# A change to a kernel

A Trainium2 kernel in Tile for eight cores. Each change is traced through the code before it is run; then its result is given, and at the end why.

## The inputs

From the reference program:

~~~python
D_MODEL = 1024
BATCH = 1
SEQ = 1024
DEPTH = 1
CHUNK = 64
D_MIX = D_MODEL
POOL_W = D_MIX // 2
POOL_WINDOWS = (2, 4, 8, 16)
N_POOL = len(POOL_WINDOWS)
POOL_GROUP = POOL_W // N_POOL
ATT_W = D_MIX - POOL_W
N_HEADS = 8
HEAD_DIM = ATT_W // N_HEADS
LEFT_CHUNKS = 8
BAND = (LEFT_CHUNKS + 1) * CHUNK
MAX_REL = 128
N_REL = 2 * MAX_REL + 1
D_FF = 2816
CONV_K = 3
PLE_DIM = 256
IN_COLS = POOL_W + 3 * ATT_W
EPS = 1e-6
kernel_name = "hybrid_pool_chunkattn_convffn_ple"
_drawn_inputs = setup_float32
def setup_float32(seed: int = 0) -> dict:
    key = jax.random.key(0)
    ks = jax.random.split(key, 20)
    f32 = jnp.float32
    nrm = lambda k, shape, s: (jax.random.normal(k, shape, f32) * s).astype(f32)
    return {
        "x": nrm(ks[0], (BATCH, SEQ, D_MODEL), 1.0),
        "p": nrm(ks[1], (DEPTH, BATCH, SEQ, PLE_DIM), 1.0),
        "norm_mix_g": 1.0 + nrm(ks[2], (DEPTH, D_MODEL), 0.02),
        "w_in": nrm(ks[3], (DEPTH, D_MODEL, IN_COLS), D_MODEL ** -0.5),
        "pool_w": nrm(ks[4], (DEPTH, N_POOL, POOL_GROUP, POOL_GROUP), POOL_GROUP ** -0.5),
        "pool_b": nrm(ks[5], (DEPTH, POOL_W), 0.01),
        "pool_scale": 1.0 + nrm(ks[6], (DEPTH, POOL_W), 0.1),
        "rel_bias": nrm(ks[7], (DEPTH, N_HEADS, N_REL), 0.5),
        "w_out": nrm(ks[8], (DEPTH, D_MIX, D_MODEL), 0.5 * D_MIX ** -0.5),
        "norm_ffn_g": 1.0 + nrm(ks[9], (DEPTH, D_MODEL), 0.02),
        "w_up": nrm(ks[10], (DEPTH, D_MODEL, 2 * D_FF), D_MODEL ** -0.5),
        "conv_w": nrm(ks[11], (DEPTH, CONV_K, D_FF), CONV_K ** -0.5),
        "conv_b": nrm(ks[12], (DEPTH, D_FF), 0.01),
        "w_down": nrm(ks[13], (DEPTH, D_FF, D_MODEL), 0.5 * D_FF ** -0.5),
        "norm_ple_g": 1.0 + nrm(ks[14], (DEPTH, D_MODEL), 0.02),
        "w_ple_gate": nrm(ks[15], (DEPTH, D_MODEL, D_MODEL), D_MODEL ** -0.5),
        "b_ple_gate": nrm(ks[16], (DEPTH, D_MODEL), 0.01),
        "w_ple": nrm(ks[17], (DEPTH, PLE_DIM, D_MODEL), 0.5 * PLE_DIM ** -0.5),
        "final_g": 1.0 + nrm(ks[18], (D_MODEL,), 0.02),
    }
def setup_float32(seed=0):
    import zlib
    import numpy as np
    out = dict(_drawn_inputs(seed))
    spreads = {}
    factors = {'norm_mix_g': 8.0,
     'pool_b': 42.288,
     'rel_bias': 3.711,
     'norm_ffn_g': 6.795,
     'conv_b': 39.396,
     'norm_ple_g': 64.0,
     'b_ple_gate': 64.0,
     'final_g': 8.423,
     'p': 2.801,
     'w_ple_gate': 4.211,
     'w_ple': 2.81}
    for name, (base, spread) in spreads.items():
        noise = np.random.default_rng([zlib.crc32(name.encode()), seed]).standard_normal(out[name].shape)
        drawn = base * np.exp(spread * noise) if base else spread * noise
        out[name] = __import__('jax').numpy.asarray(drawn.astype(out[name].dtype))
    for name, factor in factors.items():
        out[name] = (out[name] * factor).astype(out[name].dtype)
    return out
def setup_inputs():
    return {k: jnp.asarray(v).astype(jnp.bfloat16) for k, v in setup_float32(0).items()}
~~~

## The kernel

This version passes the check below.

~~~python
import numpy as np
import ml_dtypes
import concourse.bass as bass
import concourse.tile as tile
from concourse import mybir
from concourse.replica_groups import get_cc_xor_peer_info
BF = mybir.dt.bfloat16
FP = mybir.dt.float16
F32 = mybir.dt.float32
I32 = mybir.dt.int32
ACT = mybir.ActivationFunctionType
ALU = mybir.AluOpType
AX = mybir.AxisListType
EPS = 1e-6
SYNC = mybir.DependencyInfo(mybir.DependencyClass.Sync, mybir.DependencyReason.DATA)
NEG = -1e30
WINDOWS = (2, 4, 8, 16)
def input_shard_spec():
    c8 = ("core_a", "core_b", "hbm")
    return {
        "rel_bias": (None, c8, None),
    }
def _pool_tables():
    tab = np.zeros((8, 128, 3, 128), np.float32)
    tp = np.arange(128)[:, None]
    t = np.arange(128)[None, :]
    for r in range(8):
        win = WINDOWS[r // 2]
        inside = (tp <= t) & (tp > t - win)
        eye = (tp == t).astype(np.float32)
        tab[r, :, 0] = inside / win - eye
        tab[r, :, 1] = ((tp - 128) > t - win) / win
        tab[r, :, 2] = inside / np.minimum(t + 1, win) - eye
    return tab.reshape(8, 128, 384).astype(ml_dtypes.bfloat16)
def _consts():
    c = np.zeros((128, 3, 128), np.float32)
    c[:, 0] = np.eye(128)
    c[:, 1] = np.eye(128)[::-1]
    c[:, 2] = 1.0
    return c.reshape(128, 384).astype(ml_dtypes.bfloat16)
def _aug():
    a = np.zeros((4, 1024), np.float32)
    half = (np.arange(1024) % 128) >= 64
    a[0] = 1.0
    a[1] = np.where(half, -60000.0, 0.0)
    a[2] = 1.0
    a[3] = np.where(half, 0.0, 60000.0)
    return a.astype(np.float16)
def kernel(tc, ins, outs):
    nc = tc.nc
    out = outs[0]
    tab_d = nc.inline_tensor(_pool_tables(), name="pool_tab")
    const_d = nc.inline_tensor(_consts(), name="const_tab")
    aug_d = nc.inline_tensor(_aug(), name="aug_tab")
    ext_d = nc.dram_tensor("ext_bias", [1, 512], BF)
    pid = nc.sync.partition_id()
    me = bass.ds(pid, 1)
    pid2 = nc.scalar.partition_id()
    DMA = nc.sync.dma_start
    DMA2 = nc.scalar.dma_start
    DMA3 = nc.gpsimd.dma_start
    with (
        tc.sbuf_pool(name="sb", bufs=1) as sb,
        tc.sbuf_pool(name="w2", bufs=2) as w2,
        tc.psum_pool(name="pp", bufs=1) as pp,
    ):
        n_ps = [0]
        def ps(shape, dt=F32):
            n_ps[0] += 1
            return pp.tile(shape, dt, name=f"ps{n_ps[0]}", tag="ps", bufs=4)
        def psS(shape, dt=F32):
            n_ps[0] += 1
            return pp.tile(shape, dt, name=f"psS{n_ps[0]}", tag="S", bufs=2)
        big = sb.tile([128, 8192], BF, name="big")
        bigv = big[:].rearrange("p (h k r i) -> p h k r i", h=2, r=8, k=8)
        xs = sb.tile([128, 2, 8, 64], BF, name="xs")
        rB = sb.tile([128, 2, 8, 64], F32, name="rB")
        r2B = sb.tile([128, 8, 64], F32, name="r2B")
        rX = sb.tile([128, 8], F32, name="rX")
        rs_own = sb.tile([128, 2, 64], F32, name="rs_own")
        msend = [sb.tile([128, 8, 64], BF, name=f"msend{h}") for h in range(2)]
        mrecv = [sb.tile([128, 8, 64], BF, name=f"mrecv{h}") for h in range(2)]
        hn = [sb.tile([128, 8, 64], BF, name=f"hn{h}") for h in range(2)]
        gsend = [[sb.tile([128, 8, 64], BF, name=f"gsend{h}{j}") for j in range(3)] for h in range(2)]
        grecv = [[sb.tile([128, 8, 64], BF, name=f"grecv{h}{j}") for j in range(3)] for h in range(2)]
        Wc = sb.tile([128, 8, 1024], BF, name="Wc")
        FN = (128, 128, 128)
        FB = ([0, 2, 5, 8, 11, 13, 16, 19], [1, 3, 6, 9, 12, 14, 17, 20], [None, 4, 7, 10, None, 15, 18, 21])
        shared = [big[:], Wc[:], rB[:], r2B[:], rX[:]] + [m[:] for m in mrecv] + [g[:] for hh in grecv for g in hh]
        with (
            tc.collective(replica_groups=[list(range(8))], shared_outs=shared, sems=28) as cc,
            tc.manual_schedule(),
        ):
            sems = list(cc.sems)
            si = 0
            def after(dma, ins):
                tc.add_manual_dep(dma.ins, ins.ins.name, SYNC, reason="load_order")
                return dma
            def send_all(dst, src, pat):
                nonlocal si
                n = cc.remote_dma_broadcast_einops(dst, src, remote_sem=sems[si], repeat=pat)
                cc.wait_inc(sems[si], n, acquire=[dst])
                si += 1
            def a2a(dst, src):
                nonlocal si
                n = cc.remote_dma_broadcast_einops(dst, src, remote_sem=sems[si], rearrange="R p S i -> S p R i")
                cc.wait_inc(sems[si], n, acquire=[dst])
                si += 1
            def rsqrt(dst, src, x, t):
                nc.vector.tensor_scalar(x, src, 1.0 / 1024, EPS, ALU.mult, ALU.add)
                nc.vector.tensor_scalar(dst.bitcast(I32), x.bitcast(I32), -0.5, float(0x5F3759DF), ALU.mult, ALU.add)
                for _ in range(2):
                    nc.vector.scalar_tensor_tensor(t, dst, -0.5, dst, ALU.mult, ALU.mult)
                    nc.vector.tensor_tensor(t, t, x, ALU.mult)
                    nc.vector.scalar_tensor_tensor(dst, t, 1.5, dst, ALU.add, ALU.mult)
            C3 = 0.375**0.5
            def rsqrt3(dst, src, x, t, between=None):
                nc.vector.tensor_scalar(x, src, 1.0 / 1024, EPS, ALU.mult, ALU.add)
                nc.vector.tensor_scalar(dst.bitcast(I32), x.bitcast(I32), -0.5, float(0x5F3759DF), ALU.mult, ALU.add)
                nc.vector.scalar_tensor_tensor(t, dst, C3, dst, ALU.mult, ALU.mult)
                nc.vector.tensor_tensor(t, t, x, ALU.mult)
                if between is not None:
                    between()
                nc.vector.scalar_tensor_tensor(t, t, -10.0 / 3.0 * C3, t, ALU.add, ALU.mult)
                return nc.vector.scalar_tensor_tensor(dst, t, 1.875, dst, ALU.add, ALU.mult)
            def bc(col, n=64):
                return col.unsqueeze(2).to_broadcast([128, col.shape[-1], n])
            warm = sb.tile([128, 2], F32, name="warm")
            nc.vector.memset(warm[:], 0.0)
            wz = w2.tile([128, 640], BF, name="wz", tag="PT", bufs=4)
            nc.vector.memset(wz[:], 0.0)
            nc.scalar.activation(warm[:, 0:1], warm[:, 1:2], ACT.Exp)
            QT = sb.tile([128, 1024], FP, name="QT")
            KTn = sb.tile([128, 1024], FP, name="KTn")
            KTf = sb.tile([128, 1024], FP, name="KTf", tag="ktf")
            sc = sb.tile([128, 1], BF, name="sc")
            nc.gpsimd.memset(sc[:], 1.0)
            nc.vector.memset(QT[64:128, :], 0.0)
            nc.vector.memset(KTf[64:128, :], 0.0)
            nc.vector.memset(KTn[64:128, :], 0.0)
            def warm_pe(n):
                z = ps([128, 512])
                for _ in range(n):
                    nc.tensor.matmul(z[:], lhsT=wz[:, 0:128], rhs=wz[:, 0:512], start=True, stop=True)
            DMA3(ext_d[0:1, 0:128], ins["rel_bias"][0, :, 129:257])
            rb = ins["rel_bias"][0, :, 256:257]
            DMA3(ext_d[0:1, 128:256].unsqueeze(2), bass.AP(tensor=rb.tensor, offset=rb.offset, ap=[[1, 1], [0, 128], [1, 1]]))
            cst = sb.tile([128, 384], BF, name="cst")
            DMA2(cst[:], const_d[:])
            ident, anti, ones = cst[:, 0:128], cst[:, 128:256], cst[:, 256:384]
            x_own = sb.tile([128, 1024], BF, name="x_own", tag="x_own")
            xv = ins["x"][0].rearrange("(h r t) d -> h r t d", h=2, r=8)
            DMA(x_own[0:64, :], xv[0, me].rearrange("o t d -> (o t) d"))
            DMA2(x_own[64:128, :], xv[1, bass.ds(pid2, 1)].rearrange("o t d -> (o t) d"))
            prm = sb.tile([8, 128], BF, name="prm")
            DMA2(prm[:], ins["norm_mix_g"].rearrange("o (k c) -> (o k) c", c=128))
            prmc = sb.tile([32, 128], BF, name="prmc")
            cvr = sb.tile([4, 384], BF, name="cvr")
            wqk = sb.tile([128, 8, 128], BF, name="wqk", tag="wqk")
            wvu = sb.tile([128, 8, 64], BF, name="wvu")
            wi = ins["w_in"][0].rearrange("(k p) c -> p k c", p=128)
            def load_in(dst, base, eng=DMA, p=pid):
                return eng(dst, wi[:, :, bass.ds(p * 64 + base, 64)])
            load_in(wqk[:, :, 0:64], 512)
            load_in(wqk[:, :, 64:128], 1024)
            load_in(wvu[:], 1536)
            wug = sb.tile([128, 8, 128], BF, name="wug")
            pwo = sb.tile([128, 64], BF, name="pwo")
            wqkf = sb.tile([128, 8, 128], FP, name="wqkf", tag="wqkf")
            wvuf = sb.tile([128, 8, 128], FP, name="wvuf", tag="wvuf")
            ltab = sb.tile([128, 3, 128], BF, name="ltab")
            H = sb.tile([128, 2, 128], BF, name="H")
            rsrc = ins["rel_bias"][0, :, 1:2]
            hsrc = ext_d[0:1, 0:256]
            DMA(H[:, 1, :], bass.AP(tensor=rsrc.tensor, offset=rsrc.offset, ap=[[1, 128], [1, 128]]))
            DMA(H[:, 0, :], bass.AP(tensor=hsrc.tensor, offset=0, ap=[[1, 128], [1, 128]]))
            gts = sb.tile([128, 3, 1032], BF, name="gts")
            DMA3(QT[64:66, :], aug_d[0:2, :])
            DMA3(KTf[64:66, :], aug_d[2:4, :])
            DMA3(sc[64:65, 0:1], ins["rel_bias"][0, :, 256:257])
            nc.gpsimd.memset(gts[:, :, 0:8], 0.0)
            for i, n in enumerate(["norm_ffn_g", "norm_ple_g"]):
                DMA3(prmc[8 * i : 8 * i + 8, :], ins[n].rearrange("o (k c) -> (o k) c", c=128))
            DMA3(prmc[16:24, :], ins["final_g"].rearrange("(k c) -> k c", c=128))
            identf = sb.tile([128, 128], F32, name="identf", tag="identf")
            nc.vector.tensor_copy(identf[:], ident)
            warm_pe(8)
            xT = ps([128, 8, 128], BF)
            for k in range(8):
                nc.tensor.transpose(xT[:, k, :], x_own[:, 128 * k : 128 * k + 128], ident)
            sqx = w2.tile([128, 1024], BF, name="sqx", tag="ct")
            ss = sb.tile([128, 2], F32, name="ss")
            nc.scalar.activation(sqx[:, 0:512], x_own[:, 0:512], ACT.Square, accum_out=ss[:, 0:1])
            nc.vector.scalar_tensor_tensor(sqx[:, 512:1024], x_own[:, 512:1024], 1.0, x_own[:, 512:1024], ALU.mult, ALU.mult, accum_out=ss[:, 1:2])
            for q in range(2):
                c = slice(4 * q, 4 * q + 4)
                wx = nc.vector.tensor_copy(xs[:, 0, c], xT[:, c, 0:64])
                send_all(bigv[:, 0, c], xs[:, 0, c], "R p k i -> S p k R i")
            rst1 = sb.tile([128, 1], F32, name="rst1")
            rsx1 = sb.tile([128, 1], F32, name="rsx1")
            rstd1 = sb.tile([128, 1], F32, name="rstd1")
            rstt1 = sb.tile([128, 1], F32, name="rstt1")
            prmT = sb.tile([128, 64], F32, name="prmT")
            gmix = prmT[:, 0:8]
            gffn, gple, gfin = prmT[:, 16:24], prmT[:, 24:32], prmT[:, 32:40]
            tpg = ps([128, 64], BF)
            nc.tensor.transpose(tpg[:, 0:8], prm[:], ident[0:8, 0:8])
            warm_pe(9)
            nc.scalar.copy(prmT[:, 0:8], tpg[:, 0:8])
            for k in range(5):
                nc.scalar.activation(wqkf[:, k, :], wqk[:, k, :], ACT.Copy, scale=gmix[:, k : k + 1])
            nc.vector.tensor_tensor(rst1[:], ss[:, 0:1], ss[:, 1:2], ALU.add)
            rsqrt(rstd1[:], rst1[:], rsx1[:], rstt1[:])
            send_all(rX[:], rstd1[:], "R p i -> S p (R i)")
            rsb = sb.tile([128, 128], F32, name="rsb", tag="rsb")
            nc.vector.tensor_copy(rsb[:], rstd1[:].to_broadcast([128, 128]))
            prs = ps([128, 128])
            nc.tensor.transpose(prs[:], rsb[:], identf[:])
            nc.vector.tensor_copy(rs_own[:].rearrange("p h i -> p (h i)"), prs[:])
            nc.scalar.copy(xs[:, 1], xT[:, :, 64:128])
            send_all(rB[:, 0], rs_own[:, 0], "R p i -> S p R i")
            send_all(bigv[:, 1], xs[:, 1], "R p k i -> S p k R i")
            send_all(rB[:, 1], rs_own[:, 1], "R p i -> S p R i")
            nc.vector.tensor_tensor(wqkf[:, 5:8, :], wqk[:, 5:8, :], bc(gmix[:, 5:8], 128), ALU.mult)
            wf = nc.vector.tensor_tensor(wvuf[:, :, 64:128], wvu[:], bc(gmix), ALU.mult)
            nc.vector.tensor_scalar(QT[64:66, :], QT[64:66, :], sc[64:66, 0:1], None, ALU.mult)
            nc.gpsimd.memset(H[0:64, 1, 0:64], NEG)
            after(DMA(wug[:], wi[:, :, bass.ds((pid // 2) * 128, 128)]), wf)
            DMA(pwo[:], ins["pool_w"][0, bass.ds(pid // 2, 1), :, bass.ds((pid % 2) * 64, 64)].rearrange("o c d -> (o c) d"))
            DMA(ltab[:].rearrange("p a b -> p (a b)"), tab_d[me].rearrange("o p f -> (o p) f"))
            wuT = sb.tile([128, 8, 128], BF, name="wuT", tag="wuT")
            def u_turn():
                tpu = ps([128, 8, 128], BF)
                for k in range(8):
                    nc.tensor.transpose(tpu[:, k, :], wug[:, k, :], ident)
                nc.scalar.copy(wuT[:], tpu[:])
            def u_fold():
                pwu = ps([128, 8, 64])
                for k in range(8):
                    nc.tensor.matmul(pwu[:, k, :], lhsT=wuT[:, k, :], rhs=pwo[:], start=True, stop=True)
                nc.vector.tensor_tensor(wvuf[:, :, 0:64], pwu[:], bc(gmix), ALU.mult)
            psb = sb.tile([128, 2], BF, name="psb")
            colS = sb.tile([128, 1], F32, name="colS")
            colB = sb.tile([128, 1], F32, name="colB")
            for i, n in enumerate(["pool_scale", "pool_b"]):
                DMA(psb[0:64, i : i + 1], ins[n][:, bass.ds(pid * 64, 64)].rearrange("o (c u) -> (o c) u", u=1))
            DMA(cvr[0:3, :], ins["conv_w"][0, :, bass.ds((pid * 11 // 4) * 128, 384)])
            DMA(cvr[3:4, :], ins["conv_b"][:, bass.ds((pid * 11 // 4) * 128, 384)])
            def load_wc(i, w=None):
                p, c = i % 2, slice(512 * (i // 2), 512 * (i // 2) + 512)
                d = DMA(Wc[64 * p : 64 * p + 64, :, c], ins["w_out"][0, 512 * p : 512 * p + 512, c].rearrange("(r p) d -> p r d", p=64))
                if w is not None:
                    after(d, w)
            for i in range(3):
                load_wc(i)
            nc.gpsimd.memset(colS[64:128], 1.0)
            nc.gpsimd.memset(colB[64:128], 0.0)
            vu = sb.tile([128, 8, 128], BF, name="vu", tag="vu")
            rcol = sb.tile([128, 8], F32, name="rcol")
            def qk_mm(h, ks=range(8), pq=None):
                if pq is None:
                    pq = ps([128, 512])
                for k in ks:
                    nc.tensor.matmul(pq[:], lhsT=wqkf[:, k, :], rhs=bigv[:, h, k], start=(k == 0), stop=(k == 7))
                return pq
            def qk_out(h, pq):
                cols = slice(512 * h, 512 * h + 512)
                rv = rB[:, h].rearrange("p r i -> p (r i)")
                for e in range(2):
                    c = slice(512 * h + 256 * e, 512 * h + 256 * e + 256)
                    i = slice(256 * e, 256 * e + 256)
                    nc.vector.scalar_tensor_tensor(QT[0:64, c], pq[0:64, i], 0.125, rv[0:64, i], ALU.mult, ALU.mult)
                    nc.vector.tensor_tensor(KTn[0:64, c], pq[64:128, i], rv[64:128, i], ALU.mult)
                nc.gpsimd.tensor_copy(KTf[0:64, cols], KTn[0:64, cols])
            def vu_mm(h, e):
                pvu = ps([128, 4, 64])
                for t in range(4):
                    for k in range(8):
                        nc.tensor.matmul(pvu[:, t, :], lhsT=bigv[:, h, k, 2 * t : 2 * t + 2, :].rearrange("p r i -> p (r i)"), rhs=wvuf[:, k, 64 * e : 64 * e + 64], start=(k == 0), stop=(k == 7))
                return pvu
            def row_cols():
                v = rX[:].rearrange("p (b e) -> p b e", e=2)
                for h in range(2):
                    for e in range(2):
                        nc.gpsimd.tensor_copy(rcol[64 * e : 64 * e + 64, 4 * h : 4 * h + 4], v[64 * h : 64 * h + 64, :, e])
            def vu_out(h, e, pvu):
                nc.vector.tensor_tensor(vu[:, 4 * h : 4 * h + 4, 64 * e : 64 * e + 64], pvu[:], bc(rcol[:, 4 * h : 4 * h + 4]), ALU.mult)
            st = [dict() for _ in range(8)]
            def scores(t):
                b0 = max(0, 4 - t)
                q = slice(128 * t, 128 * t + 128)
                S = psS([128, 1024])
                st[t].update(S=S, b0=b0, n=640 - 128 * b0)
                for b in range(b0, 5):
                    kb = t - 4 + b
                    ks = slice(128 * kb, 128 * kb + 128)
                    o = S[:, 128 * b : 128 * b + 128]
                    if b == 0:
                        nc.tensor.matmul(o, lhsT=QT[:, q], rhs=KTf[:, ks], start=True, stop=True)
                    elif b < 3:
                        nc.tensor.matmul(o, lhsT=QT[0:65, q], rhs=KTf[0:65, ks], start=True, stop=True)
                    else:
                        nc.tensor.matmul(o, lhsT=QT[:, q], rhs=KTn[:, ks], start=True, stop=False)
                        nc.tensor.matmul(o, lhsT=H[:, b - 3, :], rhs=anti, start=False, stop=True)
            def soft_max(t):
                d = st[t]
                Sv = d["S"][:, 128 * d["b0"] : 640]
                nm = w2.tile([128, 1], F32, name="nm", tag="nm", bufs=3)
                nc.vector.tensor_reduce(nm[:], Sv, AX.X, ALU.max, negate=True)
                d["nm"] = nm
            def soft_exp(t):
                d = st[t]
                if "nm" not in d:
                    soft_max(t)
                Sv = d["S"][:, 128 * d["b0"] : 640]
                nm = d["nm"]
                d["P"] = w2.tile([128, 640], BF, name="P", tag="P", bufs=3)
                d["sm"] = w2.tile([128, 1], F32, name="sm", tag="sm", bufs=3)
                nc.scalar.activation(d["P"][:, : d["n"]], Sv, ACT.Exp, bias=nm[:, 0:1], accum_out=d["sm"][:, 0:1])
            def soft_norm(t):
                d = st[t]
                rs = w2.tile([128, 1], F32, name="rs", tag="rs")
                nc.vector.reciprocal(rs[:], d["sm"][:])
                nc.vector.tensor_scalar(d["P"][:, : d["n"]], d["P"][:, : d["n"]], rs[:, 0:1], None, ALU.mult)
            def flip(t):
                d = st[t]
                n = d["n"]
                pt = ps([128, 640], BF)
                PT = w2.tile([128, 640], BF, name="PT", tag="PT", bufs=4)
                d["PT"] = PT
                for b in range(n // 128):
                    nc.tensor.transpose(pt[:, 128 * b : 128 * b + 128], d["P"][:, 128 * b : 128 * b + 128], ident)
                d["cp"] = (pt, PT, n)
            def flip_copy(t):
                pt, PT, n = st[t]["cp"]
                if t in (0, 2, 3, 5, 7):
                    nc.scalar.copy(PT[:, :n], pt[:, :n])
                else:
                    nc.vector.tensor_copy(PT[:, :n], pt[:, :n])
            def values(t):
                d = st[t]
                nb = d["n"] // 128
                po = ps([128, 128])
                d["po"] = po
                nc.tensor.matmul(po[0:64, :], lhsT=vu[:, t, 0:64], rhs=ltab[:, 2 if t == 0 else 0, :], start=True, stop=(t == 0))
                if t > 0:
                    nc.tensor.matmul(po[0:64, :], lhsT=vu[:, t - 1, 0:64], rhs=ltab[:, 1, :], start=False, stop=True)
                for b in range(nb):
                    nc.tensor.matmul(po[64:128, :], lhsT=vu[:, t - nb + 1 + b, 64:128], rhs=d["PT"][:, 128 * b : 128 * b + 128], start=(b == 0), stop=(b == nb - 1))
            def values_out(t):
                h, tt = divmod(t, 4)
                return nc.scalar.activation(msend[h][:, 2 * tt : 2 * tt + 2, :].rearrange("p s i -> p (s i)"), st[t]["po"][:], ACT.Identity, bias=colB[:, 0:1], scale=colS[:, 0:1])
            mx = [dict(), dict()]
            def mix_mm(h, i):
                pm = ps([128, 4, 64])
                mx[h]["pm", i] = pm
                for o in range(4):
                    oc = 128 * (4 * i + o)
                    for r in range(8):
                        nc.tensor.matmul(pm[:, o, :], lhsT=Wc[:, r, oc : oc + 128], rhs=mrecv[h][:, r, :], start=(r == 0), stop=(r == 7))
            def mix_res(h, i, between=None, arg=None):
                c = slice(4 * i, 4 * i + 4)
                if i == 0:
                    mx[h]["hr"] = sb.tile([128, 8, 64], F32, name=f"hr{h}")
                    mx[h]["sq"] = w2.tile([128, 8, 64], BF, name="sq", tag="sq")
                    if h == 1:
                        mx[h]["hg"] = w2.tile([128, 8, 64], F32, name="hg", tag="th", bufs=1)
                hr, sq = mx[h]["hr"], mx[h]["sq"]
                nc.vector.tensor_tensor(hr[:, c], mx[h]["pm", i][:], xs[:, h, c], ALU.add)
                if between is not None:
                    between(arg)
                if h == 0:
                    wh = nc.vector.tensor_tensor(hn[0][:, c], hr[:, c], bc(gffn[:, c]), ALU.mult)
                    send_all(bigv[:, 0, c], hn[0][:, c], "R p k i -> S p k R i")
                    load_up(2 + i, wh)
                    if i == 1:
                        load_ple(wh)
                else:
                    nc.gpsimd.tensor_tensor(mx[h]["hg"][:, c], hr[:, c], bc(gffn[:, c]), ALU.mult)
                nc.scalar.activation(sq[:, c], hr[:, c], ACT.Square)
            def mix_sum(h):
                pn = ps([128, 64])
                mx[h]["pn"] = pn
                for k in range(8):
                    nc.tensor.matmul(pn[:], lhsT=ones, rhs=mx[h]["sq"][:, k, :], start=(k == 0), stop=(k == 7))
            def mix_norm(h, between=None):
                x = w2.tile([128, 64], F32, name="rsx", tag="rsx")
                t = w2.tile([128, 64], F32, name="rst", tag="rst")
                rstd = w2.tile([128, 64], F32, name="rstd", tag="rstd")
                r2 = rsqrt3(rstd[:], mx[h]["pn"][:], x[:], t[:], between)
                if h == 0:
                    send_all(r2B[:], rstd[:], "R p i -> S p R i")
                    return
                w = nc.vector.tensor_tensor(hn[h][:], mx[h]["hg"][:], rstd[:].unsqueeze(1).to_broadcast([128, 8, 64]), ALU.mult)
                send_all(bigv[:, h], hn[h][:], "R p k i -> S p k R i")
                return w
            wple = sb.tile([128, 2, 1024], BF, name="wple")
            p_own = sb.tile([128, 256], BF, name="p_own", tag="p_own")
            pT = sb.tile([128, 2, 128], BF, name="pT", tag="pT")
            pl = sb.tile([128, 2, 8, 64], F32, name="pl")
            def ple_t():
                tp = ps([128, 2, 128], BF)
                for k in range(2):
                    nc.tensor.transpose(tp[:, k, :], p_own[:, 128 * k : 128 * k + 128], ident)
                nc.vector.tensor_copy(pT[:], tp[:])
            plps = []
            def ple_mm(h):
                plps.append(ps([128, 8, 64]))
                for o in range(8):
                    for k in range(2):
                        nc.tensor.matmul(plps[h][:, o, :], lhsT=wple[:, k, 128 * o : 128 * o + 128], rhs=pT[:, k, 64 * h : 64 * h + 64], start=(k == 0), stop=(k == 1))
            def ple_out():
                for h in range(2):
                    nc.scalar.mul(pl[:, h], plps[h][:], 0.5)
            wg = sb.tile([128, 8, 384], BF, name="wg")
            wv = sb.tile([128, 8, 384], BF, name="wv")
            wu = ins["w_up"][0].rearrange("(k p) f -> p k f", p=128)
            wd = sb.tile([128, 22, 1024], BF, name="wd")
            wds = ins["w_down"][0].rearrange("(b p) d -> p b d", p=128)
            wpg = [None, None]
            pv = ins["p"][0, 0].rearrange("(h r t) d -> h r t d", h=2, r=8)
            def load_ple(w):
                for h in range(2):
                    after(DMA(p_own[64 * h : 64 * h + 64, :], pv[h, me].rearrange("o t d -> (o t) d")), w)
                DMA(wple[:], ins["w_ple"][0].rearrange("(k p) d -> p k d", p=128))
            def load_up(i, w=None):
                t, e, c = ((wg, 0, slice(0, 4)), (wg, 0, slice(4, 8)), (wv, 1, slice(0, 4)), (wv, 1, slice(4, 8)))[i]
                d = DMA(t[:, c], wu[:, c, bass.ds((pid * 11 // 4) * 128 + 2816 * e, 384)])
                if w is not None:
                    after(d, w)
            def load_wd(i, ins_):
                if i == 0:
                    after(DMA(wd[:, 0:2, :], wds[:, 0:2, :]), ins_)
                if i == 3:
                    after(DMA(wd[:, 3:13:3, :], wds[:, 3:13:3, :]), ins_)
                bs = (slice(2, 12, 3), slice(13, 20, 3), None, slice(14, 21, 3), slice(4, 11, 3), slice(15, 22, 3))[i]
                after(DMA(wd[:, bs, :], wds[:, bs, :]), ins_)
            def load_gate(i, ins_):
                wpg[i] = sb.tile([128, 4, 1024], BF, name=f"wpg{i}", tag=f"w8{i}")
                after(DMA(wpg[i][:], ins["w_ple_gate"][0, 512 * i : 512 * i + 512].rearrange("(k p) d -> p k d", p=128)), ins_)
            load_up(0)
            q0 = qk_mm(0)
            row_cols()
            v0 = vu_mm(0, 1)
            qk_out(0, q0)
            nc.gpsimd.tensor_copy(colS[0:64], psb[0:64, 0:1])
            nc.gpsimd.tensor_tensor(colB[0:64], psb[0:64, 0:1], psb[0:64, 1:2], ALU.mult)
            cvT = sb.tile([128, 3, 4], F32, name="cvT")
            dg = sb.tile([128, 8, 128], BF, name="dg", tag="wqk")
            def params():
                tpr = ps([128, 64], BF)
                tpc = ps([128, 3, 4], BF)
                nc.tensor.transpose(tpr[:, 0:24], prmc[0:24, :], ident[0:24, 0:24])
                nc.vector.tensor_copy(prmT[:, 16:40], tpr[:, 0:24])
                for j in range(3):
                    nc.tensor.transpose(tpc[0 : FN[j], j, :], cvr[0:4, 128 * j : 128 * j + FN[j]], ident[0:4, 0:4])
                nc.vector.tensor_copy(cvT[:], tpc[:])
            scores(0)
            scores(1)
            soft_exp(0)
            soft_exp(1)
            vu_out(0, 1, v0)
            soft_norm(0)
            scores(2)
            soft_exp(2)
            flip(0)
            flip_copy(0)
            soft_norm(1)
            scores(3)
            soft_exp(3)
            flip(1)
            flip_copy(1)
            q1 = qk_mm(1)
            soft_norm(2)
            soft_norm(3)
            flip(2)
            flip_copy(2)
            flip(3)
            flip_copy(3)
            qk_out(1, q1)
            u_turn()
            v1 = vu_mm(1, 1)
            scores(4)
            soft_exp(4)
            u_fold()
            scores(5)
            soft_max(5)
            vu_out(1, 1, v1)
            u0 = vu_mm(0, 0)
            soft_exp(5)
            vu_out(0, 0, u0)
            soft_norm(4)
            for t in range(4):
                values(t)
                w3 = values_out(t)
            load_wc(3, w3)
            load_up(1)
            a2a(mrecv[0][:], msend[0][:])
            u1 = vu_mm(1, 0)
            vu_out(1, 0, u1)
            scores(6)
            soft_max(6)
            params()
            mix_mm(0, 0)
            soft_exp(6)
            flip(4)
            soft_norm(5)
            flip_copy(4)
            scores(7)
            mix_res(0, 0, soft_norm, 6)
            soft_max(7)
            mix_mm(0, 1)
            flip(5)
            flip_copy(5)
            soft_exp(7)
            values(4)
            values_out(4)
            flip(6)
            mix_res(0, 1)
            flip_copy(6)
            soft_norm(7)
            values(5)
            values_out(5)
            values(6)
            values_out(6)
            upd = {}
            def up_mm(h, j, es=range(2), ks=range(8)):
                f = FN[j]
                if (h, j) not in upd:
                    upd[h, j] = psS([128, 2, 512])
                for e in es:
                    for k in ks:
                        nc.tensor.matmul(upd[h, j][0:f, e, :], lhsT=(wg, wv)[e][:, k, 128 * j : 128 * j + f], rhs=bigv[:, h, k], start=(k == 0), stop=(k == 7))
            def up_gate(h, j):
                f = FN[j]
                pu = upd[h, j]
                o = 8 + 512 * h
                ct = w2.tile([128, 512], F32, name="ct", tag="ct")
                val = pu[0:f, 1, :]
                if h == 0:
                    rv = r2B[0:f].rearrange("p r i -> p (r i)")
                    ev = nc.vector.tensor_tensor(gts[0:f, j, o : o + 512], pu[0:f, 0, :], rv, ALU.mult)
                    vs = w2.tile([128, 512], F32, name="vs", tag="vs")
                    val = vs[0:f]
                    nc.vector.tensor_tensor(val, pu[0:f, 1, :], rv, ALU.mult)
                    nc.scalar.activation(ct[0:f], gts[0:f, j, o : o + 512], ACT.Identity, bias=cvT[0:f, j, 3:4], scale=cvT[0:f, j, 2:3])
                else:
                    ev = nc.scalar.copy(gts[0:f, j, o : o + 512], pu[0:f, 0, :])
                    nc.scalar.activation(ct[0:f], pu[0:f, 0, :], ACT.Identity, bias=cvT[0:f, j, 3:4], scale=cvT[0:f, j, 2:3])
                    if j == 0:
                        val = w2.tile([128, 512], F32, name="vs", tag="vs")[0:f]
                        nc.vector.tensor_copy(val, pu[0:f, 1, :])
                return ev, ct, val
            def up_conv(h, j, ct, val):
                f = FN[j]
                o = 8 + 512 * h
                nc.vector.scalar_tensor_tensor(ct[0:f], gts[0:f, j, o - 1 : o + 511], cvT[0:f, j, 1:2], ct[0:f], ALU.mult, ALU.add)
                nc.vector.scalar_tensor_tensor(ct[0:f], gts[0:f, j, o - 2 : o + 510], cvT[0:f, j, 0:1], ct[0:f], ALU.mult, ALU.add)
                ge = w2.tile([128, 512], F32, name="ge", tag="ge")
                nc.scalar.activation(ge[0:f], ct[0:f], ACT.Gelu)
                return ge
            def up_send(h, j, ge, val):
                f = FN[j]
                nc.vector.tensor_tensor(gsend[h][j][0:f].rearrange("p s i -> p (s i)"), ge[0:f], val, ALU.mult)
                a2a(grecv[h][j][0:f], gsend[h][j][0:f])
            bgz = None
            for h in range(2):
                for j in range(3):
                    if (h, j) == (1, 0):
                        ple_mm(0)
                        ple_mm(1)
                    if (h, j) == (0, 0):
                        up_mm(0, 0, (0,), range(4))
                        flip(7)
                        flip_copy(7)
                        mix_sum(0)
                        up_mm(0, 0, (1,), range(4))
                        values(7)
                        w7 = values_out(7)
                        a2a(mrecv[1][:], msend[1][:])
                        load_wd(0, w7)
                        load_wd(1, w7)
                        mix_norm(0)
                        nc.scalar.activation(warm[:, 0:1], warm[:, 1:2], ACT.Gelu)
                        up_mm(0, 0, ks=range(4, 8))
                    elif (h, j) != (0, 1):
                        up_mm(h, j)
                    if (h, j) == (0, 0):
                        mix_mm(1, 0)
                        mix_mm(1, 1)
                    if (h, j) == (1, 0):
                        ple_out()
                    ev, ct, val = up_gate(h, j)
                    if (h, j) == (0, 0):
                        mix_res(1, 0)
                        mix_res(1, 1)
                    ge = up_conv(h, j, ct, val)
                    if (h, j) != (0, 0):
                        up_send(h, j, ge, val)
                    i = 3 * h + j
                    if i == 0:
                        bgz = sb.tile([128, 1024], BF, name="bgz", tag="ktf")
                        nc.gpsimd.memset(bgz[:], 0.0)
                        up_mm(0, 1, (0,))
                        mix_sum(1)
                        ple_t()
                        hn1 = mix_norm(1)
                        up_send(0, 0, ge, val)
                        up_mm(0, 1, (1,))
                        nc.gpsimd.tensor_tensor(dg[:], ident.unsqueeze(1).to_broadcast([128, 8, 128]), bc(gfin, 128), ALU.mult)
                        load_wd(3, hn1)
                        DMA(bgz[0:1, :], ins["b_ple_gate"][:])
                    elif 1 < i < 4:
                        load_wd(i + 2, ev)
                    elif i >= 4:
                        load_gate(i - 4, ev)
            dn = [dict(), dict()]
            mhalf = sb.tile([128, 1], F32, name="mhalf")
            nc.gpsimd.memset(mhalf[:], -0.5)
            def down_mm(h, j, os):
                if "pd" not in dn[h]:
                    if h == 0:
                        pd = ps([128, 8, 64])
                        dn[h]["pd"] = [pd[:, 0:4, :], pd[:, 4:8, :]]
                    else:
                        dn[h]["pd"] = [psS([128, 4, 64])[:] for _ in range(2)]
                pd = dn[h]["pd"]
                for o in os:
                    for r, b in enumerate(FB[j]):
                        if b is None:
                            continue
                        nc.tensor.matmul(
                            pd[o // 4][:, o % 4, :],
                            lhsT=wd[:, b, 128 * o : 128 * o + 128],
                            rhs=grecv[h][j][:, r, :],
                            start=(j == 0 and o % (8 - 4 * h) == 0 and r == 0),
                            stop=(j == 2 and o % (8 - 4 * h) == 7 - 4 * h and r == 7),
                            skip_group_check=True,
                        )
            HALF = (slice(0, 4), slice(4, 8))
            def down_out(h):
                h2 = sb.tile([128, 8, 64], F32, name=f"h2{h}", tag=("wqkf", "wvuf")[h])
                sq = w2.tile([128, 8, 64], BF, name="sq", tag="sq")
                hp = w2.tile([128, 8, 64], BF, name="hp", tag="hp")
                dn[h].update(h2=h2, sq=sq, hp=hp)
                parts = HALF
                for c in parts:
                    i = c.start // 4
                    nc.vector.tensor_tensor(h2[:, c], dn[h]["pd"][i][:, c.start - 4 * i : c.stop - 4 * i], mx[h]["hr"][:, c], ALU.add)
                    nc.scalar.activation(sq[:, c], h2[:, c], ACT.Square)
                    if c.start == 0:
                        nc.vector.tensor_tensor(hp[:, c], h2[:, c], bc(gple[:, c]), ALU.mult)
                c = HALF[1]
                nc.vector.tensor_tensor(hp[:, c], h2[:, c], bc(gple[:, c]), ALU.mult)
                if h == 1:
                    h2p = w2.tile([128, 2, 64], F32, name="h2p", tag="h2p", bufs=1)
                    dn[h]["h2p"] = h2p
                    nc.gpsimd.tensor_tensor(h2p[:], h2[:, 6:8], pl[:, h, 6:8], ALU.add)
            def down_norm(h):
                pn = ps([128, 64])
                for k in range(8):
                    if h == 0 and k == 4:
                        down_mm(1, 0, range(4, 8))
                    nc.tensor.matmul(pn[:], lhsT=ones, rhs=dn[h]["sq"][:, k, :], start=(k == 0), stop=(k == 7))
                x = w2.tile([128, 64], F32, name="rsx", tag="rsx")
                t = w2.tile([128, 64], F32, name="rst", tag="rst")
                rstd = w2.tile([128, 64], F32, name="rstd", tag="rstd")
                rsqrt3(rstd[:], pn[:], x[:], t[:])
                sd = w2.tile([128, 64], BF, name="sd", tag="sd")
                nc.vector.tensor_tensor(sd[:], x[:], rstd[:], ALU.mult)
                dn[h].update(rstd=rstd, sd=sd)
            def gate_mm(h, kh, oh):
                if "pg" not in dn[h]:
                    dn[h]["pg"] = [ps([128, 4, 64]) for _ in range(2)]
                pg = dn[h]["pg"][oh]
                for o in range(4):
                    for k in range(4):
                        oc = 128 * (4 * oh + o)
                        nc.tensor.matmul(pg[:, o, :], lhsT=wpg[kh][:, k, oc : oc + 128], rhs=dn[h]["hp"][:, 4 * kh + k, :], start=(kh == 0 and o == 0 and k == 0), stop=False, skip_group_check=True)
            def gate_bias(h, oh):
                for o in range(4):
                    oc = 128 * (4 * oh + o)
                    nc.tensor.matmul(dn[h]["pg"][oh][:, o, :], lhsT=bgz[:, oc : oc + 128], rhs=dn[h]["sd"][:], start=False, stop=(o == 3), skip_group_check=True)
            def gate_elem(h):
                d = dn[h]
                z = w2.tile([128, 8, 64], F32, name="th", tag="th", bufs=1)
                hb = w2.tile([128, 8, 64], BF, name="hb", tag="hb")
                sq = w2.tile([128, 8, 64], BF, name="sq", tag="sq")
                d.update(hb=hb, sqf=sq)
                for oh, c in enumerate(HALF):
                    nc.vector.tensor_tensor(z[:, c], d["pg"][oh][:], d["rstd"][:].unsqueeze(1).to_broadcast([128, 4, 64]), ALU.mult)
                    nc.scalar.activation(z[:, c], z[:, c], ACT.Tanh, scale=0.5)
                if h == 1:
                    nc.gpsimd.tensor_tensor(z[:, 6:8], z[:, 6:8], pl[:, h, 6:8], ALU.mult)
                    nc.gpsimd.tensor_tensor(hb[:, 6:8], z[:, 6:8], d["h2p"][:], ALU.add)
                for c in (HALF[0], slice(4, 6)) if h == 1 else HALF:
                    nc.vector.scalar_tensor_tensor(z[:, c], z[:, c], 1.0, pl[:, h, c], ALU.add, ALU.mult)
                    nc.vector.tensor_tensor(hb[:, c], d["h2"][:, c], z[:, c], ALU.add)
                for c in HALF:
                    nc.scalar.activation(sq[:, c], hb[:, c], ACT.Square)
            def gate_fin_mm(h):
                d = dn[h]
                sl = slice(64 * h, 64 * h + 64)
                pn = ps([128, 1])
                pot = psS([128, 2, 512])
                po = [pot[:, q] for q in range(2)]
                d.update(pn=pn, po=po)
                for q in range(2):
                    for k in range(4 * q, 4 * q + 4):
                        nc.tensor.matmul(po[k // 4][sl, 128 * (k % 4) : 128 * (k % 4) + 128], lhsT=d["hb"][:, k, :], rhs=dg[:, k, :], start=True, stop=True)
                    for k in range(4 * q, 4 * q + 4):
                        nc.tensor.matmul(pn[sl, :], lhsT=d["sqf"][:, k, :], rhs=ones[:, 0:1], start=(k == 0), stop=(k == 7))
            def gate_fin(h, pieces):
                sl = slice(64 * h, 64 * h + 64)
                pn, po = dn[h]["pn"], dn[h]["po"]
                rf = sb.tile([128, 1], F32, name=f"rf{h}")
                xv_ = sb.tile([128, 1], F32, name=f"xv{h}")
                nc.vector.tensor_scalar(xv_[sl], pn[sl, :], 1.0 / 1024, EPS, ALU.mult, ALU.add)
                nc.gpsimd.tensor_tensor(rf[sl], xv_[sl], mhalf[sl], ALU.pow)
                fin = Wc[:]
                ov = out[0].rearrange("(h r t) d -> h t r d", h=2, r=8)
                w = 1024 // pieces
                cols = [slice(w * c, w * c + w) for c in range(pieces)]
                if h == 0:
                    for q in range(2):
                        nc.scalar.activation(fin[sl, 0, 512 * q : 512 * q + 512], po[q][sl, :], ACT.Copy, scale=rf[sl, 0:1])
                else:
                    for e in range(2):
                        cs = slice(256 * e, 256 * e + 256)
                        nc.scalar.activation(fin[sl, 0, cols[e]], po[0][sl, cs], ACT.Copy, scale=rf[sl, 0:1])
                        nc.vector.tensor_scalar(fin[sl, 0, cols[2 + e]], po[1][sl, cs], rf[sl, 0:1], None, ALU.mult)
                    cols = [cols[i] for i in (0, 2, 1, 3)]
                to_root(fin, sl, cols)
                for i, cs in enumerate(cols):
                    (DMA, DMA2)[i % 2 == 0 and h == 1](ov[h][:, :, cs], fin[sl, :, cs])
            def to_root(fin, sl, cols):
                nonlocal si
                ss_ = sems[si : si + len(cols)]
                si += len(cols)
                for arm in tc.SwitchCoreId([mybir.EngineType.Pool], n=512):
                    r = arm.logical % 8
                    root = arm.logical - r
                    if r:
                        peer = get_cc_xor_peer_info(arm.logical, r, node_id_4=arm.node_id_4)
                        for s_, cs in zip(ss_, cols):
                            cc.remote_dma(
                                fin[sl, r, cs],
                                fin[sl, 0, cs],
                                remote_sem=s_,
                                pid=peer.peer_pid,
                                routing_id=peer.peer_routing_id,
                                dma_engine_mask=peer.peer_dma_mask,
                            )
                    else:
                        total = sum(get_cc_xor_peer_info(root + q, q, node_id_4=arm.node_id_4).peer_dma_mask.bit_count() for q in range(1, 8))
                        for s_, cs in zip(ss_, cols):
                            cc.wait_inc(s_, total, acquire=[fin[sl, 1:8, cs]])
            O8 = range(8)
            for j in range(3):
                down_mm(0, j, O8)
            down_out(0)
            down_mm(1, 0, range(4))
            down_norm(0)
            for kh in range(2):
                for oh in range(2):
                    gate_mm(0, kh, oh)
            gate_bias(0, 0)
            gate_bias(0, 1)
            gate_elem(0)
            down_mm(1, 1, O8)
            down_mm(1, 2, O8)
            down_out(1)
            gate_fin_mm(0)
            gate_fin(0, 1)
            down_norm(1)
            gate_mm(1, 0, 0)
            gate_mm(1, 0, 1)
            gate_mm(1, 1, 0)
            gate_mm(1, 1, 1)
            gate_bias(1, 0)
            gate_bias(1, 1)
            gate_elem(1)
            gate_fin_mm(1)
            gate_fin(1, 4)
~~~

## The check

Each version is built for the chip and then run in the instruction-level simulator with its race detector on. The run must end, and the outputs must be finite and agree with the reference within bounds. A version can fail by a data race, a semaphore race, a deadlock, NaN or inf, wrong values, a read of memory that it has not written, or a refusal by the build. The simulator fills memory that was never written with NaN and refuses most reads of bytes that still belong to an earlier tile. Tile gives a tile its slot at its first write; tiles of one tag take their slots in the order in which the code first writes them, while other ready work may be reordered; a deadlock over slots is found when the kernel is built. The race detector takes semaphore waits and drains, with what follows from them, as order. Queue order serves between TensorE's matmuls and transposes, except in the row-tile case below; on another engine it does not order a compute instruction's write after an earlier compute instruction's read, whatever the distance. It also counts as data races, when nothing orders them, two engines on one PSUM bank and 32-partition quadrant, reads included; two matmuls from different row tiles of one tiling mode into one bank and quadrant; and two Pool instructions in which different Q7 cores both read or both write the same 16 partitions, the cores being counted from each operand's start partition. A wait on an engine's compute instruction covers its earlier compute instructions. Most reads of SBUF or PSUM bytes last written under another tensor's name are refused, padding included.

## Change 1, to the kernel above

~~~diff
--- before.py
+++ after.py
@@ -233,7 +233,8 @@
                 tpu = ps([128, 8, 128], BF)
                 for k in range(8):
                     nc.tensor.transpose(tpu[:, k, :], wug[:, k, :], ident)
-                nc.scalar.copy(wuT[:], tpu[:])
+                nc.scalar.copy(wuT[:, 0:4], tpu[:, 0:4])
+                nc.vector.tensor_copy(wuT[:, 4:8], tpu[:, 4:8])
             def u_fold():
                 pwu = ps([128, 8, 64])
                 for k in range(8):
@@ -251,7 +252,7 @@
                 d = DMA(Wc[64 * p : 64 * p + 64, :, c], ins["w_out"][0, 512 * p : 512 * p + 512, c].rearrange("(r p) d -> p r d", p=64))
                 if w is not None:
                     after(d, w)
-            for i in range(3):
+            for i in range(4):
                 load_wc(i)
             nc.gpsimd.memset(colS[64:128], 1.0)
             nc.gpsimd.memset(colB[64:128], 0.0)
@@ -263,15 +264,15 @@
                 for k in ks:
                     nc.tensor.matmul(pq[:], lhsT=wqkf[:, k, :], rhs=bigv[:, h, k], start=(k == 0), stop=(k == 7))
                 return pq
-            def qk_out(h, pq):
-                cols = slice(512 * h, 512 * h + 512)
+            def qk_out(h, pq, es=range(2)):
                 rv = rB[:, h].rearrange("p r i -> p (r i)")
-                for e in range(2):
+                for e in es:
                     c = slice(512 * h + 256 * e, 512 * h + 256 * e + 256)
                     i = slice(256 * e, 256 * e + 256)
                     nc.vector.scalar_tensor_tensor(QT[0:64, c], pq[0:64, i], 0.125, rv[0:64, i], ALU.mult, ALU.mult)
                     nc.vector.tensor_tensor(KTn[0:64, c], pq[64:128, i], rv[64:128, i], ALU.mult)
-                nc.gpsimd.tensor_copy(KTf[0:64, cols], KTn[0:64, cols])
+                    if h == 0 or e == 1:
+                        nc.gpsimd.tensor_copy(KTf[0:64, c], KTn[0:64, c])
             def vu_mm(h, e):
                 pvu = ps([128, 4, 64])
                 for t in range(4):
@@ -284,7 +285,12 @@
                     for e in range(2):
                         nc.gpsimd.tensor_copy(rcol[64 * e : 64 * e + 64, 4 * h : 4 * h + 4], v[64 * h : 64 * h + 64, :, e])
             def vu_out(h, e, pvu):
-                nc.vector.tensor_tensor(vu[:, 4 * h : 4 * h + 4, 64 * e : 64 * e + 64], pvu[:], bc(rcol[:, 4 * h : 4 * h + 4]), ALU.mult)
+                es = slice(64 * e, 64 * e + 64)
+                if h == 0:
+                    nc.vector.tensor_tensor(vu[:, 0:4, es], pvu[:], bc(rcol[:, 0:4]), ALU.mult)
+                else:
+                    for t in range(4, 8):
+                        nc.scalar.activation(vu[:, t, es], pvu[:, t - 4, :], ACT.Copy, scale=rcol[:, t : t + 1])
             st = [dict() for _ in range(8)]
             def scores(t):
                 b0 = max(0, 4 - t)
@@ -438,7 +444,6 @@
             def load_gate(i, ins_):
                 wpg[i] = sb.tile([128, 4, 1024], BF, name=f"wpg{i}", tag=f"w8{i}")
                 after(DMA(wpg[i][:], ins["w_ple_gate"][0, 512 * i : 512 * i + 512].rearrange("(k p) d -> p k d", p=128)), ins_)
-            load_up(0)
             q0 = qk_mm(0)
             row_cols()
             v0 = vu_mm(0, 1)
@@ -459,43 +464,45 @@
             scores(1)
             soft_exp(0)
             soft_exp(1)
+            soft_norm(0)
             vu_out(0, 1, v0)
-            soft_norm(0)
             scores(2)
             soft_exp(2)
+            soft_norm(1)
+            q1 = qk_mm(1)
             flip(0)
             flip_copy(0)
-            soft_norm(1)
-            scores(3)
-            soft_exp(3)
             flip(1)
             flip_copy(1)
-            q1 = qk_mm(1)
+            scores(3)
+            qk_out(1, q1, (0,))
+            soft_max(3)
+            u_turn()
+            soft_exp(3)
             soft_norm(2)
-            soft_norm(3)
+            v1 = vu_mm(1, 1)
             flip(2)
             flip_copy(2)
+            qk_out(1, q1, (1,))
+            u_fold()
+            scores(4)
+            soft_exp(4)
+            soft_norm(3)
+            scores(5)
+            soft_max(5)
+            u0 = vu_mm(0, 0)
             flip(3)
             flip_copy(3)
-            qk_out(1, q1)
-            u_turn()
-            v1 = vu_mm(1, 1)
-            scores(4)
-            soft_exp(4)
-            u_fold()
-            scores(5)
-            soft_max(5)
-            vu_out(1, 1, v1)
-            u0 = vu_mm(0, 0)
-            soft_exp(5)
             vu_out(0, 0, u0)
             soft_norm(4)
             for t in range(4):
                 values(t)
                 w3 = values_out(t)
-            load_wc(3, w3)
+            load_up(0, w3)
             load_up(1)
             a2a(mrecv[0][:], msend[0][:])
+            soft_exp(5)
+            vu_out(1, 1, v1)
             u1 = vu_mm(1, 0)
             vu_out(1, 0, u1)
             scores(6)
~~~

### Trace

1. Hunks in the diff's order.
 - `u_turn`: the one scalar copy of `tpu` (one 2 KiB PSUM bank, tag `ps`) becomes a scalar copy of blocks 0:4 and a vector copy of blocks 4:8 into `wuT`.
 - `load_wc`: `range(4)`, so the fourth `w_out` quarter loads early with no manual dependency.
 - `qk_out`: new argument `es`; the `KTf` copy moves inside the loop under `if h == 0 or e == 1` and uses `c` in place of `cols`.
 - `vu_out`: for h=1, four scalar activations with `scale=rcol[:, t : t + 1]` replace one vector multiply.
 - `load_up(0)` leaves its place before `qk_mm(0)`.
 - Softmax order: `q1` earlier, `qk_out(1, q1, ...)` in two calls, `soft_max(3)` added, `u_turn`, `v1`, `u_fold`, `u0` and flips moved, `load_up(0, w3)` replaces `load_wc(3, w3)`, and `soft_exp(5)` and `vu_out(1, 1, v1)` go after the first `a2a`. Tags `ps`, `S`, `P`, `sm`, `nm`, `PT` are touched.

2. `u_turn`. Two engines read one bank, all quadrants. The Trainium skill (PSUM) says that even reads by two engines on one bank and quadrant collide, so is something ordering them? Tile's dependency tracking serializes two engines on one bank of one tensor, and both reads are of the same tile `tpu`. `u_fold` reads all eight blocks of `wuT`, and blocks 0:4 plus 4:8 cover them. Closed. Both destinations are SBUF, so there is no write-width rule in play.

3. `load_wc(3)`: p = 1, c = 512:1024, rows 64:128. It fills `Wc[64:128, :, 512:1024]`, a piece disjoint from i = 0, 1, 2. The first reader is `mix_mm(0, 0)` and the remote writes to `fin` come only at the end. Nothing reads or writes that piece earlier. Closed.

4. `load_up(0, w3)` writes `wg[:, 0:4]`; the first reader is `up_mm(0, 0, (0,), range(4))`, much later. The sync queue then waits on `values_out(3)`; does anything that `values_out(3)` needs sit behind it on that queue? `ltab`, `pwo`, `psb` and `wug` were all issued earlier. Closed.

5. `qk_out` by hand. Call `qk_out(0, q0)`, es = 0, 1:
 - e=0: c = 0:256; writes `QT`, `KTn`, and `KTf[0:64, 0:256]` since h == 0.
 - e=1: c = 256:512; likewise `KTf[0:64, 256:512]`.
 Call `qk_out(1, q1, (0,))`: e=0, c = 512:768; writes `QT` and `KTn`. The condition is `h == 0` false, `e == 1` false, so no `KTf` copy.
 Call `qk_out(1, q1, (1,))`: e=1, c = 768:1024; the condition holds and the copy is `KTf[0:64, 768:1024]` from `KTn[0:64, 768:1024]`.
 The old copy used `cols` = 512:1024, so the new one leaves out `KTf[0:64, 512:768]`.

6. Does anything else write `KTf[0:64, 512:768]`? The other writers are `nc.vector.memset(KTf[64:128, :], 0.0)` and `DMA3(KTf[64:66, :], aug_d[2:4, :])`. Both touch only partitions 64 and up. `bgz` takes the same tag `ktf`, but later and as another tile. So no line writes those bytes.

7. Are those bytes read? In `scores(t)`, kb = t - 4 + b and `KTf` serves b < 3.
 - t=4: kb = 0, 1, 2, columns 0:384. Written.
 - t=5: kb = 1, 2, 3, columns 128:512. Written.
 - t=6: kb = 2, 3, 4. At b=2, `nc.tensor.matmul(o, lhsT=QT[0:65, q], rhs=KTf[0:65, ks], ...)` has ks = 512:640. Rows 0:64 there were never written.
 - t=7: kb = 3, 4, 5; b=1 reads 512:640 and b=2 reads 640:768, both inside the hole.
 The copied range 768:1024 would be blocks 6 and 7, which no `scores` call reads from `KTf`. The condition therefore keeps the half nobody needs and drops the needed one.

8. Could the read bytes hold something finite? `KTf` is the first tile of its tag in the bufs=1 pool `sb`, allotted at its memset near the start of the kernel, so no earlier tile's data belongs there. The simulator has NaN there. The matmul contracts over partitions 0:65, so every element of that score block for t=6 would be NaN, then `P`, and the outputs.

9. Remaining places: `vu_out` for h=1. Reads `pvu[:, t - 4, :]` for t = 4..7, PSUM fp32 on ScalarE, with a [128, 1] scale; the Trainium skill (ScalarE) allows a per-partition scale operand. `rcol` columns 4:8 come from `row_cols()`. `values(0..3)` read `vu` blocks 0..3 only, so the late `vu_out(1, 1, v1)` is in time for `values(4)`. Closed.

10. Slots. `S`, two slots: `scores(5)` follows `soft_exp(3)`, `scores(6)` follows `soft_exp(4)`, and `scores(7)` follows `soft_exp(5)`. `P`, three: before `soft_exp(6)`, P4 and P5 are live. `nm` and `sm`: never above three. `PT`: PT0..PT3 are held until `values(0..3)`, four slots, with `wz` finished. `ps`, four: at `flip(3)` the live tiles are v1, u0 and its `pt`, three. In the values loop v1 stays live beside each `po`. Since slots come from a free pool, the counts fit. A strict rotation would make `flip(3)` wait for v1, but the free pool description speaks against that.

11. Earlier reads in the new order: `scores(3)` before `qk_out(1, ...)` needs only columns up to 511 of `QT`, `KTn` and `KTf`. `scores(4)` and `scores(5)` come after both `qk_out(1, ...)` calls. Closed; the hole of step 5 stands alone.

12. Weighing. The missing `KTf[0:64, 512:768]` is certain on every schedule and every core, and is first met at `scores(6)`, b=2. It is a read of memory that was never written; NaN in the scores is its consequence, so the read names the failure and NaN is the second choice. A slot deadlock is the lesser possibility. The forecast is a failure by the unwritten read.

Verdict before the run: it reads memory that it has not written, or goes out of bounds (chance of passing: 3 in 100).

### Result

The version read memory that it had not written, or went out of bounds.

~~~text
concourse.bass_interp.WorkerFailure: Worker process crashed during simulation: 1 (exit code 1), 2 (exit code 1), 3 (exit code 1), 4 (exit code 1), 5 (exit code 1), 6 (exit code 1), 7 (exit code 1), 8 (exit code 1)
Worker 1 raised RuntimeError: Attempt to read data for sbuf tensor KTf_144 (id: 35) accessed memory that's partially uninitialized
(The other workers' errors are in this exception's `raised`, and on stderr.)
~~~

## Trying a fix

Step 5 found it: `if h == 0 or e == 1:` leaves `KTf[0:64, 512:768]` unwritten, the part of `KTf_144` that the message calls partially uninitialized. A repair must copy the h=1 half with e == 0, blocks 4 and 5, which steps 6 and 7 show unwritten and read.

~~~diff
--- before.py
+++ after.py
@@ -272,5 +272,5 @@
                     nc.vector.scalar_tensor_tensor(QT[0:64, c], pq[0:64, i], 0.125, rv[0:64, i], ALU.mult, ALU.mult)
                     nc.vector.tensor_tensor(KTn[0:64, c], pq[64:128, i], rv[64:128, i], ALU.mult)
-                    if h == 0 or e == 1:
+                    if h == 0 or e == 0:
                         nc.gpsimd.tensor_copy(KTf[0:64, c], KTn[0:64, c])
             def vu_mm(h, e):
~~~

Copies now cover columns 0:768 of `KTf`, hence blocks 0 to 5, all that `scores` takes from it; `KTn` serves blocks 6 and 7. The copy follows its `KTn` write, and no tile or slot is added. The remaining risk is a fault of the reordered softmax that the early stop hid. Counts of `ps`, `S`, `P` and `PT` fit, and the reads of `bigv[:, 0]` still precede the send of `msend[0]`, so a pass is likely. Chance of passing: 91 in 100.

The patched version passed the check.

The run confirms that the changed condition cures the fault: `KTf[0:64, 512:768]` is written before its readers, and the reordered softmax also passes. The patched version was not run on a chip. No order is added. Every move of the change stays, and the only copy left out, `KTf[0:64, 768:1024]`, is one that no `scores` call reads. The printed code shows no other place to mend.

## Why change 1 failed

The rule comes from the check: most reads of memory that the version has not written are refused, this matmul's read of `KTf` among them, and bytes beside it that were written do not help. Before the change, one copy over `cols` covered both halves of h=1 once both had been written to `KTn`.

A chip (not run) would be harmed: by the code, leftover SBUF contents would serve as keys for those score blocks.

The trace in hindsight. One step names a wrong line, without effect on the verdict: step 3 gives `mix_mm(0, 0)` as the first reader of `Wc[64:128, :, 512:1024]`, but that call reads columns 0:512 (`oc` = 0 to 384), and the first reader of the piece is `mix_mm(0, 1)`, which comes later still. Steps 5 to 7 decided it. Step 12's certainty on every core fits the crash of all eight workers; that `scores(6)` is the first reader stays likely, since the message gives no instruction. The patched version keeps the `ps`, `S`, `P` and `PT` order of step 10, the split reads of `tpu` in step 2 and the scalar `vu_out` of step 9, so its pass settles those doubts for the check. Step 10 leaned on the free pool description for the strict-rotation doubt.

To carry over. When a whole-range copy is split into per-half copies under a condition, list the columns each call writes and compare them with the columns every reader indexes, block by block.
